# A change to a kernel

A Trainium2 kernel in raw Bass. Each change is traced through the code before it is run; then its result is given, and at the end why.

## The inputs

From the reference program:

~~~python
D_MODEL = 1024
BATCH = 1
SEQ = 2048
DEPTH = 1
D_MIX = D_MODEL
HEAD_DIM = 64
W_A = D_MIX // 4
W_B = D_MIX // 4
W_C = D_MIX - W_A - W_B
N_HEADS_A = W_A // HEAD_DIM
N_Q_HEADS = W_C // HEAD_DIM
GQA_GROUP = 4
N_KV_HEADS = N_Q_HEADS // GQA_GROUP
KV_W = N_KV_HEADS * HEAD_DIM
CHUNK = 128
CONV_WIDTH = 31
CONV_PAD = CONV_WIDTH // 2
WINDOW = 128
BLOCK = 128
N_BUCKETS = 32
MAX_DISTANCE = 128
LN_EPS = 1e-5
NEG_INF = -1e30
DEEPNORM_ALPHA = (2 * DEPTH) ** 0.25
DEEPNORM_BETA = (8 * DEPTH) ** -0.25
SPLITS = (W_A, W_A, W_A,
          W_B, W_B, W_B,
          W_C, KV_W, KV_W, W_C)
D_IN = 3 * W_A + 3 * W_B + 2 * W_C + 2 * KV_W
ATTN_WIDTH = 3 * D_MODEL // 4
N_ATTN_HEADS = ATTN_WIDTH // HEAD_DIM
CONV_WIDTH_2 = D_MODEL - ATTN_WIDTH
MIX_WIDTH = ATTN_WIDTH + CONV_WIDTH_2
IN_WIDTH = 4 * ATTN_WIDTH + 4 * CONV_WIDTH_2
CONV_K = 3
DILATED_PATTERNS = ((128, 1), (512, 4), (2048, 16))
ROPE_THETA = 10000.0
NORM_EPS = 1e-6
_drawn_inputs = setup_inputs
def setup_inputs(seed=0):
    out = dict(first_inputs(seed))
    for name, value in second_inputs(seed + 1).items():
        if name != "x":
            out[name + "_2"] = value
    return out
def setup_inputs(seed=0):
    import zlib
    import numpy as np
    out = dict(_drawn_inputs(seed))
    spreads = {}
    factors = {'gmlp_ln_g': 7.308,
     'gmlp_ln_b': 8.0,
     'b_spatial': 3.601,
     'conv_b': 8.0,
     'conv_ln_g': 6.17,
     'conv_ln_b': 8.0,
     'attn_sink': 64.0,
     'rel_bias': 3.238,
     'norm_pre_g_2': 3.735,
     'norm_post_g_2': 46.444}
    for name, (base, spread) in spreads.items():
        noise = np.random.default_rng([zlib.crc32(name.encode()), seed]).standard_normal(out[name].shape)
        drawn = base * np.exp(spread * noise) if base else spread * noise
        out[name] = __import__('jax').numpy.asarray(drawn.astype(out[name].dtype))
    for name, factor in factors.items():
        out[name] = (out[name] * factor).astype(out[name].dtype)
    return out
~~~

## The kernel

This version passes the check below. Parts that the changes do not touch are left out, as marked.

~~~python
import concourse.bass as bass
from concourse import mybir
F32 = mybir.dt.float32
FR = mybir.dt.float32r
FH = mybir.dt.float16
BF = mybir.dt.bfloat16
ALU = mybir.AluOpType
ACT = mybir.ActivationFunctionType
S, D = 2048, 1024
NT = S // 128
NEG = -1e30
LN_EPS = 1e-5
RMS_EPS = 1e-6
DEEPNORM = 2 ** 0.25
PATTERNS = (1, 4, 16)
PSCALE = 1024.0
# ... lines 17 to 35 left out
    def wait(self, *after):
        for sem, n in flat(after):
            if self.seen.get(sem, 0) < n:
                self.seen[sem] = n
                self.eng.wait_ge(sem.h, n)
    def do(self, fn, *after, sem=None, by=1):
        self.wait(*after)
        ins = fn(self.eng)
        if sem is None:
            return None
        ins.then_inc(sem.h, by)
        return sem.bump(by)
class Ring:
    def __init__(self, bufs, sems=None):
        self.bufs, self.sems = bufs, sems
        self.free = [[] for _ in bufs]
        self.i = -1
    def take(self):
        self.i = (self.i + 1) % len(self.bufs)
        free, self.free[self.i] = self.free[self.i], []
        return self.i, self.bufs[self.i], free
def two_block_program(nc, A, out, ctx, stack):
    pe, act, dve, pool, sp = (Queue(e) for e in (nc.tensor, nc.scalar, nc.vector, nc.gpsimd, nc.sync))
    queues = (pe, act, dve, pool, sp)
    sems = []
# ... lines 61 to 64 left out
    def scratch(name, shape, dt=F32):
        return nc.dram_tensor("scr_" + name, shape, dt, kind="Internal").ap()
    def f(ap):
        return ap.bitcast(F32)
    p_tr, p_mm, p_s, p_pt, p_o = (sem("pe_" + n) for n in ("tr", "mm", "s", "pt", "o"))
    a_ev, a_hi, a_ex, a_pt = (sem("act_" + n) for n in ("ev", "hi", "ex", "pt"))
    d_st, d_ev, d_lo, d_mx, d_nm, d_pt, d_cv = (sem("dve_" + n) for n in ("st", "ev", "lo", "mx", "nm", "pt", "cv"))
    g_pw, g_w, g_el = (sem("pool_" + n) for n in ("pw", "w", "el"))
    m_const = sem("dma_const")
    slot_sems = {}
    def slots(name, n):
        if name not in slot_sems:
            slot_sems[name] = [sem(f"dma_{name}{i}") for i in range(n)]
        return slot_sems[name]
    marked = {}
    def phase_end():
        new = [(s, s.n) for s in sems if s.n > marked.get(s, 0)]
# ... lines 82 to 85 left out
    def sb(name, shape, dt=F32, scope=ctx):
        return scope.enter_context(nc.sbuf_tensor(name, shape, dt))
    banks = [ctx.enter_context(nc.psum_tensor(f"bank{i}", [128, 512], F32)) for i in range(8)]
    bank_free = [[] for _ in range(8)]
    class Banks:
        def __init__(self, ids):
            self.ids, self.i = ids, -1
        def take(self):
            self.i = (self.i + 1) % len(self.ids)
            b = self.ids[self.i]
            free, bank_free[b] = bank_free[b], []
            return b, banks[b], free
    def copy_hi(q):
        return (lambda e, o, i: e.activation(o, i, ACT.Copy)) if q is act else (lambda e, o, i: e.tensor_copy(o, i))
    ident = sb("ident", [128, 128])
    sink = sb("sink", [128, 8])
# ... lines 102 to 113 left out
    for dst, src in (
        (ident[:], A["c_ident"]),
        (sink[:], A["attn_sink"].partition_broadcast(128).rearrange("p a h -> p (a h)")),
        (gT[:], A["ln_in_g"].rearrange("(t p) -> p t", p=128)),
        (bT[:], A["ln_in_b"].rearrange("(t p) -> p t", p=128)),
        (g2T[:], A["norm_pre_g_2"].rearrange("(t p) -> p t", p=128)),
# ... lines 120 to 191 left out
        def __init__(self, tag, scope, w, n=2, width=256):
# ... lines 193 to 196 left out
        def load(self, cols, hi=None, lo=None):
            i, raw, free = self.raw.take()
            at = 0
            for c, n in cols:
                t = sp.do(lambda e, raw=raw, at=at, c=c, n=n: e.dma_start(raw[:, :, at:at + n], self.w[:, :, c:c + n]),
                          free, sem=self.raw.sems[i], by=16)
                at += n
            j = None
            hfree = []
            if hi is None:
                j, hb, hfree = self.hi.take()
                hi, lo = hb[:], self.lo[j][:]
            t_h = pool.do(lambda e, raw=raw, hi=hi: e.tensor_copy(hi, raw[:]), t, hfree, sem=g_w)
            t_l = pool.do(lambda e, raw=raw, hi=hi, lo=lo: e.tensor_tensor(lo, raw[:], f(hi), ALU.subtract), t_h, sem=g_w)
            self.raw.free[i] = [t_l]
            return j, hi, lo, t_l
# ... lines 213 to 221 left out
    class Dense:
        def __init__(self, weights, xh, xl, bk):
            self.w, self.xh, self.xl, self.bk, self.loaded = weights, xh, xl, bk, []
        def load(self, chunk):
            self.loaded.append((chunk, self.w.load(chunk[0])))
        def group(self, chunk, w, g, ready=None):
            (cols, kind, evacuate), (j, wh, wl, t_w) = chunk, w
            xh, xl = self.xh, self.xl
            pe.wait(t_w, ready)
            steps = {"f": ("f0", "f1"), "n": ("n0", "n1"), "fv": ("f0", "v")}[kind]
            for step in steps:
                b, bank, bfree = self.bk.take()
                pe.wait(bfree)
                if step[0] == "f":
                    u = int(step[1])
                    fs, ss = slice(128 * u, 128 * u + 128), slice(512 * g, 512 * g + 512)
                    t = products(bank[:], lambda k: (wh[:, k, fs], wl[:, k, fs]), lambda k: (xh[:, k, ss], xl[:, k, ss]), 8, p_mm)
                    i = 4 * u + g
                elif step[0] == "n":
                    i = 2 * g + int(step[1])
                    for u in range(2):
                        ss = slice(256 * i + 128 * u, 256 * i + 128 * u + 128)
                        t = products(bank[:, 256 * u:256 * u + 256], lambda k: (xh[:, k, ss], xl[:, k, ss]),
                                     lambda k: (wh[:, k, :], wl[:, k, :]), 8, p_mm)
                else:
                    i = 4 + g
                    for u in range(4):
                        ss = slice(512 * g + 128 * u, 512 * g + 128 * u + 128)
                        t = products(bank[:, 128 * u:128 * u + 128], lambda k: (xh[:, k, ss], xl[:, k, ss]),
                                     lambda k: (wh[:, k, 128:256], wl[:, k, 128:256]), 8, p_mm)
                bank_free[b] = flat_list(evacuate(bank, i, t))
                self.w.hi.free[j] = [t]
        def run(self, chunks, then=None):
# ... lines 255 to 257 left out
            for n, c in enumerate(chunks):
                if n + 1 < len(order):
                    self.load(order[n + 1])
                chunk, w = self.loaded.pop(0)
# ... lines 262 to 264 left out
        def run_with_norm(self, norm, first, then):
            for c in first:
                self.load(c)
            norm.scale(0)
            for g in range(4):
# ... lines 270 to 279 stand in the diff
        def __init__(self, tag, scope, n=3, t=2):
            self.f = Ring([sb(f"{tag}s{i}", [128, 512], scope=scope) for i in range(n)], slots("sf", 4))
            self.h = Ring([sb(f"{tag}sh{i}", [128, 512], FR, scope=scope) for i in range(2)], slots("sh", 2))
            self.l = Ring([sb(f"{tag}sl{i}", [128, 512], FR, scope=scope) for i in range(2)], slots("sl", 2))
            self.t = Ring([sb(f"{tag}st{i}", [128, 512], scope=scope) for i in range(t)])
        def store(self, ring, i, buf, dst, src, after):
            t = sp.do(lambda e: e.dma_start(dst, src), after, sem=ring.sems[i], by=16)
# ... lines 287 to 289 left out
        def plain(self, dst_of, func, scale=1.0):
            def evacuate(bank, i, t):
                j, buf, free = self.f.take()
                t1 = act.do(lambda e: e.activation(buf[:], bank[:], func, scale=scale), t, free, sem=a_ev)
# ... lines 294 to 297 left out
        def silu2(self, dst_of):
            def evacuate(bank, i, t):
# ... lines 300 to 302 left out
                t2 = dve.do(lambda e: e.scalar_tensor_tensor(buf[:], tb[:], 1.0, bank[:], ALU.add, ALU.mult), t1, free, sem=d_ev)
# ... lines 304 to 308 left out
        def split(self, src, scale, t, hi_dst, lo_dst, shape=None):
# ... lines 310 to 344 left out
    qh, ql = scratch("qh", [512, S]), scratch("ql", [512, S])
    kh, kl = scratch("kh", [128, S]), scratch("kl", [128, S])
# ... lines 347 to 398 left out
                        t1 = act.do(lambda e: e.activation(ain[:, cols], bank[:], ACT.Copy, scale=0.5), t, conv_state["free"], sem=a_ev)
# ... lines 400 to 439 left out
    with stack() as s1:
# ... lines 441 to 458 left out
                def load(i, dst, src):
                    return sp.do(lambda e: e.dma_start(dst, src), sem=ld[i], by=16)
# ... lines 461 to 528 left out
        with stack() as sc:
            bias = sb("bias", [128, 8, 384], scope=sc)
            with stack() as s2:
# ... lines 532 to 543 left out
                t4 = pe.do(lambda e, bank=bank: e.matmul(bank[0:8, :], relb[:], oneh[:], start=True, stop=True), bfree, t1, t2, sem=p_mm)
                t5 = dve.do(lambda e, bank=bank: e.tensor_tensor(tt[:], bank[0:8, :], mrow[:], ALU.add), t4, t3, sem=d_ev)
                bank_free[b] = [t5]
                t6 = sp.do(lambda e: e.dma_start(toep, tt[:]), t5, sem=ld[3], by=16)
                for h in range(8):
                    src = bass.AP(toep.tensor, h * 512, [[1, 128], [1, 384]])
                    t7 = sp.do(lambda e, src=src, h=h: e.dma_start(brev[:, h, :], src), t6, sem=ld[4], by=16)
                for h in range(8):
                    b, bank, bfree = bk.take()
                    t8 = pe.do(lambda e, h=h, bank=bank: e.matmul(bank[:, 0:384], flip[:], brev[:, h, :], start=True, stop=True), bfree, t7, t_fl, sem=p_mm)
                    t9 = act.do(lambda e, h=h, bank=bank: e.activation(bias[:, h, :], bank[:, 0:384], ACT.Copy, scale=-1.0), t8, sem=a_ev)
                    bank_free[b] = [t9]
                phase_end()
            kT = [sb(f"kT{n}", [128, S], FR, scope=sc) for n in ("A", "B", "l")]
# ... lines 558 to 569 stand in the diff
            t_k = sp.do(lambda e: e.dma_start(f(kT[2][:]), kl), sem=ld[0], by=16)
# ... lines 571 to 642 stand in the diff
                                                      m_[:, 3, :].unsqueeze(2).to_broadcast([128, 8, 64]), ALU.mult), t4, t, sem=d_ev)
                bank_free[b] = [t5]
                mx.free[qs["mxi"]] = [t5]
                i, g, gfree = qs["gate"]
# ... lines 647 to 683 stand in the diff
            wl_ = sb(f"{tag}L", [128, 8, D], FR, scope=scope)
            raw = Ring([sb(f"{tag}R{i}", [128, 8, 256], scope=scope) for i in range(2)], slots("w", 2))
            wv = w.rearrange("(t p) n -> p t n", p=128)
            toks = []
            for c in range(4):
                i, r, free = raw.take()
                cs = slice(256 * c, 256 * c + 256)
                t = sp.do(lambda e, r=r, cs=cs: e.dma_start(r[:], wv[:, :, cs]), free, sem=raw.sems[i], by=16)
                t1 = act.do(lambda e, r=r, cs=cs: e.activation(wh_[:, :, cs], r[:], ACT.Copy), t, sem=a_hi)
                t2 = dve.do(lambda e, r=r, cs=cs: e.tensor_tensor(wl_[:, :, cs], r[:], f(wh_[:, :, cs]), ALU.subtract), t1, sem=d_lo)
# ... lines 694 to 745 left out
                    t_n = pool.do(lambda e, xb=xb: e.tensor_tensor(xb[:], xb[:], bc["pb"][:], ALU.add), t_n, sem=g_el)
# ... lines 747 to 751 left out
    k2h, k2l = scratch("k2h", [768, S]), scratch("k2l", [768, S])
    v23 = scratch("v23", [S, 12 * 192], BF)
    sg2 = scratch("sg2", [S, 768])
    c2h, c2l = scratch("c2h", [256, S]), scratch("c2l", [256, S])
    part = [[scratch(f"part{i}_{j}", [S, 132]) for j in range(6)] for i in range(3)]
    y2 = scratch("y2", [S, 768])
    with stack() as sc:
# ... lines 759 to 773 left out
        with stack() as s2:
            stg = Stage("s2", s2, n=0)
            cosT = sb("cosT", [128, S], scope=s2)
# ... lines 777 to 780 left out
            t_cs = sp.do(lambda e: e.dma_start(cosT[:], A["c_cos"]), sem=ld[0], by=16)
            t_cs = sp.do(lambda e: e.dma_start(sinT[:], A["c_sin"]), sem=ld[0], by=16)
            rbk = Banks([6, 7])
            rope_todo = []
            def rope_flush():
                while rope_todo:
                    (k, qb, t1, dh, dl, r, c) = rope_todo.pop(0)
                    rb, rbank, rfree = rbk.take()
                    t2 = pe.do(lambda e: e.matmul(rbank[:], rotm[:], qb[:], start=True, stop=True), t1, rfree, t_rot, sem=p_mm)
# ... lines 790 to 796 stand in the diff
            def rope_evac(dh, dl, r0, scale):
                def evacuate(bank, i, t):
                    r, c = r0 + 128 * (i // 4), 512 * (i % 4)
                    rope_flush()
                    k, qb, qfree = qf.take()
                    t1 = act.do(lambda e: e.activation(qb[:], bank[:], ACT.Copy, scale=scale), t, qfree, sem=a_ev)
# ... lines 803 to 815 left out
        with stack() as s2:
# ... lines 817 to 829 left out
                        state[i] = act.do(lambda e: e.activation(uin[:, cols], bank[:], ACT.Copy), t, cs["free"], sem=a_ev)
# ... lines 831 to 841 left out
            def bg_chunk(c):
                state = {}
                def evacuate(bank, i, t):
# ... lines 845 to 849 left out
                    k, tb, tfree = stg.t.take()
                    t1 = act.do(lambda e: e.activation(tb[:], bank[:], ACT.Tanh, scale=0.5), t, tfree, sem=a_ev)
                    t2 = dve.do(lambda e: e.scalar_tensor_tensor(tb[:], tb[:], 1.0, bank[:], ALU.add, ALU.mult), t1, sem=d_cv)
                    t3 = dve.do(lambda e: e.scalar_tensor_tensor(tb[:], tb[:], 0.5, acc[:, cols], ALU.mult, ALU.mult), t2, state[i - 4], sem=d_cv)
                    t4 = stg.split(tb[:], 1.0, t3, c2h[128 * c:128 * c + 128, cols], c2l[128 * c:128 * c + 128, cols])
# ... lines 855 to 858 left out
            gates = [([(G2 + 256 * c, 256)], "n", stg.silu2(nat(sg2, 256 * c))) for c in range(3)]
            chunks = [hc0, ([(B2, 128), (GC2, 128)], "f", bg_chunk(0)), gates[0],
                      ([(H2 + 128, 128), (C2 + 128, 128)], "f", hc_chunk(1)), ([(B2 + 128, 128), (GC2 + 128, 128)], "f", bg_chunk(1)),
                      *gates[1:]]
# ... lines 863 to 877 stand in the diff
        t_mask = sp.do(lambda e: e.dma_start(mask2[:], A["c_mask2"]), sem=ld[0], by=16)
        yo = slots("yo", 1)
        sbk, tbk, obk = Banks([0, 1, 2, 3]), Banks([4, 5]), Banks([6, 7])
        def load_pair(j):
            i, buf, free = qk.take()
            for hh in range(2):
                rows = slice(128 * j + 64 * hh, 128 * j + 64 * hh + 64)
                for r in range(2):
# ... lines 886 to 892 stand in the diff
            v = x.rearrange("(b p r) c -> r p b c", p=128, r=d)
            if d == 16:
                yield slice(0, 16), x.rearrange("(p r) c -> p r c", r=16)[:, :, c:c + n]
            else:
                for r in range(d):
                    yield slice(r * nb, r * nb + nb), v[r][:, :, c:c + n]
        def load_values(j, d):
            i, buf, free = vr.take()
            for gs, view in rows_of(v23, d, 384 * j, 384):
                t = sp.do(lambda e: e.dma_start(buf[:, gs, :], view), free, sem=vr.sems[i], by=16)
            return (i, buf, t)
        def scores2(un):
            j, d, g, pair, val, o = un
            nb = NT // d
            r, b = g // nb, g % nb
            nk = 2 if b else 1
            w = 128 * nk
# ... lines 910 to 967 stand in the diff
                    pc = slice(w * hh + 128 * c, w * hh + 128 * c + 128)
                    for m, (a, part_) in enumerate(((ph, 0), (ph, 1), (ph, 2), (pl, 0), (pl, 1))):
                        vc = slice(192 * hh + 64 * part_, 192 * hh + 64 * part_ + 64)
                        first, last = c == 0 and m == 0, c == nk - 1 and m == 4
                        t = pe.do(lambda e: e.matmul(dst, a[:, pc], vt[:, v0 + c, vc], start=first, stop=last), sem=p_o if last and hh else None)
            pth.free[i] = [t]
            if g % 4 == 3:
                t5 = act.do(lambda e, buf=o["buf"]: e.activation(buf[:, g - 3:g + 1, 0:128], bank[:].rearrange("p (g c) -> p g c", g=4), ACT.Copy),
                            t, o["free"], sem=a_ev)
                bank_free[bnk] = [t5]
            if g == 15:
# ... lines 979 to 1046 stand in the diff
            oi, obuf, ofree = ob.take()
# ... lines 1048 to 1063 stand in the diff
        yn = Ring([sb(f"yn{i}", [128, 4, 768], scope=sc) for i in range(2)], slots("yn", 2))
        yt2 = Ring([[sb(f"y2t{n}{i}", [128, 8, 512], FR, scope=sc) for n in "hl"] for i in range(2)], slots("y2", 2))
        pg = sb("pg2", [128, D], scope=sc)
        xr = Ring([sb(f"x2r{i}", [128, D], scope=sc) for i in range(2)], slots("xr", 2))
        yo_ = Ring([sb(f"yo{i}", [128, D], scope=sc) for i in range(2)], slots("out", 2))
# ... lines 1069 to 1071 left out
        tbk, mbk = Banks([0, 1]), Banks([2, 3, 4, 5, 6, 7])
        def turn(g):
            i, yb, free = yn.take()
            t_y = sp.do(lambda e: e.dma_start(yb[:], y2[512 * g:512 * g + 512, :].rearrange("(t p) c -> p t c", p=128)), free, sem=yn.sems[i], by=16)
# ... lines 1076 to 1079 left out
            for k in range(6):
# ... lines 1081 to 1086 left out
                t2 = dve.do(lambda e, k=k, bank=bank: e.tensor_tensor(ytl[:, k, :], bank[:], f(yth[:, k, :]), ALU.subtract), t1, sem=d_lo)
# ... lines 1088 to 1166 left out
~~~

## The check

Each version is built for the chip and then run in the instruction-level simulator with its race detector on. The run must end, and the outputs must be finite and agree with the reference within bounds. A version can fail by a data race, a semaphore race, a deadlock, NaN or inf, wrong values, a read of memory that it has not written, or a refusal by the build. The simulator fills memory that was never written with NaN and refuses most reads of bytes that still belong to an earlier tile.

## Change 1, to the kernel above

~~~diff
--- before.py
+++ after.py
@@ -270,10 +270,12 @@
                 t = norm.turn(g, self.bk)
                 if g < 3:
                     norm.scale(g + 1)
-                for chunk, w in self.loaded[:2]:
-                    self.group(chunk, w, g, t)
+                pair = self.loaded[:2]
+                self.group(*pair[0], g, t)
+                if g == 3:
+                    self.load(then)
+                self.group(*pair[1], g, t)
             self.loaded = self.loaded[2:]
-            self.load(then)
     def flat_list(x):
         return list(flat(x if isinstance(x, list) else [x]))
     class Stage:
@@ -558,12 +560,12 @@
             vt = sb("vt", [128, NT, 2 * 192], BF, scope=sc)
             nsink = sb("nsink", [128, 8], scope=sc)
             qring = Ring([[sb(f"qT{n}{i}", [128, 4, 512], FR, scope=sc) for n in "AB"] for i in range(2)], slots("q", 2))
-            gring = Ring([sb(f"cg{i}", [128, 512], scope=sc) for i in range(2)], slots("cg", 2))
-            smr = Ring([sb(f"sm{i}", [128, 384], scope=sc) for i in range(4)])
-            pr = Ring([sb(f"pr{i}", [128, 384], scope=sc) for i in range(4)])
+            gring = Ring([sb(f"cg{i}", [128, 512], scope=sc) for i in range(3)], slots("cg", 3))
+            smr = Ring([sb(f"sm{i}", [128, 384], scope=sc) for i in range(3)])
+            pr = Ring([sb(f"pr{i}", [128, 384], scope=sc) for i in range(5)])
             pth = Ring([sb(f"pth{i}", [128, 384], FH, scope=sc) for i in range(4)])
             ptl = [sb(f"ptl{i}", [128, 384], FH, scope=sc) for i in range(4)]
-            mx = Ring([sb(f"mx{i}", [128, 5, 8], scope=sc) for i in range(2)])
+            mx = Ring([sb(f"mx{i}", [128, 5, 8], scope=sc) for i in range(3)])
             for g in range(2):
                 for r in range(2):
                     sp.do(lambda e: e.dma_start(f(kT[g][64 * r:64 * r + 64, :]), kh[64 * g:64 * g + 64, :]), sem=ld[0], by=16)
@@ -571,72 +573,75 @@
             t_v = sp.do(lambda e: e.dma_start(vt[:], v3.rearrange("(t p) c -> p t c", p=128)), sem=ld[1], by=16)
             t_ns = dve.do(lambda e: e.tensor_scalar(nsink[:], sink[:], -1.0, None, ALU.mult), sem=d_nm)
             sbk, tbk, obk = Banks([0, 1, 2, 3]), Banks([4, 5]), Banks([6, 7])
-            pend = []
-            qs = None
-            def scores(n, j, qs):
+            def scores(n, h, qs):
                 lo_t, hi_t = max(n - 1, 0), min(n + 2, NT)
                 w = 128 * (hi_t - lo_t)
                 off = 128 * (lo_t - n + 1)
-                qq, t_q = qs["buf"], qs["t"]
-                bs_ = [sbk.take() for _ in range(2)]
-                pe.wait(t_q, t_k, bs_[0][2], bs_[1][2])
+                hh, j = h // 4, h % 4
+                q, pp = qs["buf"][hh], slice(64 * hh, 64 * hh + 64)
+                b, bank, bfree = sbk.take()
+                pe.wait(qs["t"], t_k, bfree)
                 qc, kc = slice(128 * (n % 4), 128 * (n % 4) + 128), slice(128 * lo_t, 128 * lo_t + w)
-                ts = []
-                for hh in range(2):
-                    pp, bank = slice(64 * hh, 64 * hh + 64), bs_[hh][1]
-                    pe.do(lambda e: e.matmul(bank[:, 0:w], qq[hh][:, j, qc], kT[hh][:, kc], start=True, stop=False))
-                    ts.append(pe.do(lambda e: e.matmul(bank[:, 0:w], qq[hh][pp, j, qc], kT[2][pp, kc], start=False, stop=True), sem=p_s))
-                qs["last"] = ts[1]
+                pe.do(lambda e: e.matmul(bank[:, 0:w], q[:, j, qc], kT[hh][:, kc], start=True, stop=False))
+                t = pe.do(lambda e: e.matmul(bank[:, 0:w], q[pp, j, qc], kT[2][pp, kc], start=False, stop=True), sem=p_s)
+                qs["last"] = t
                 m_ = qs["mx"]
-                out_ = []
-                for hh in range(2):
-                    h = j + 4 * hh
-                    b, bank, _ = bs_[hh]
-                    i, sm, free = smr.take()
-                    t2 = dve.do(lambda e: e.tensor_tensor_reduce(
-                        sm[:, 0:w], bank[:, 0:w], bias[:, h, off:off + w], 1.0, nsink[:, h:h + 1], ALU.add, ALU.min, m_[:, 0, h:h + 1]),
-                        ts[hh], t_ns, free, qs["mxfree"], sem=d_mx)
-                    bank_free[b] = [t2]
-                    k, pb, pfree = pr.take()
-                    t4 = act.do(lambda e: e.activation(
-                        pb[:, 0:w], sm[:, 0:w], ACT.Exp, bias=m_[:, 0, h:h + 1], scale=-1.0, accum_out=m_[:, 2, h:h + 1]),
-                        t2, pfree, qs["mxfree"], sem=a_ex)
-                    smr.free[i] = [t4]
-                    out_.append((n, h, lo_t, hi_t, w, k, pb, t4, qs))
-                return out_
-            def weigh(n, h, lo_t, hi_t, w, k, pb, t4, qs):
+                i, sm, free = smr.take()
+                t2 = dve.do(lambda e: e.tensor_tensor_reduce(
+                    sm[:, 0:w], bank[:, 0:w], bias[:, h, off:off + w], 1.0, nsink[:, h:h + 1], ALU.add, ALU.min, m_[:, 0, h:h + 1]),
+                    t, t_ns, free, qs["mxfree"], sem=d_mx)
+                bank_free[b] = [t2]
+                return {"n": n, "h": h, "t0": lo_t, "nk": hi_t - lo_t, "w": w, "qs": qs, "sm": (i, sm), "t_sm": t2}
+            def exps(u):
+                w, h, qs, (i, sm) = u["w"], u["h"], u["qs"], u["sm"]
+                m_ = qs["mx"]
+                k, pb, pfree = pr.take()
+                t = act.do(lambda e: e.activation(
+                    pb[:, 0:w], sm[:, 0:w], ACT.Exp, bias=m_[:, 0, h:h + 1], scale=-1.0, accum_out=m_[:, 2, h:h + 1]),
+                    u["t_sm"], pfree, qs["mxfree"], sem=a_ex)
+                smr.free[i] = [t]
+                u["p"], u["t_p"] = (k, pb), t
+                if h == 7:
+                    qs["t_ex"] = t
+                    t1 = dve.do(lambda e: e.tensor_tensor(m_[:, 3, :], sink[:], m_[:, 0, :], ALU.add), u["t_sm"], sem=d_nm)
+                    qs["t_sink"] = act.do(lambda e: e.activation(m_[:, 4, :], m_[:, 3, :], ACT.Exp), t1, sem=a_ev)
+            def turn1(u):
+                w, (k, pb) = u["w"], u["p"]
                 b, bank, bfree = tbk.take()
-                pe.wait(bfree, t4)
-                for c in range(hi_t - lo_t):
-                    t = pe.do(lambda e, c=c, bank=bank: e.transpose(bank[:, 128 * c:128 * c + 128], pb[:, 128 * c:128 * c + 128], ident[:]),
-                              sem=p_pt if c == hi_t - lo_t - 1 else None)
+                pe.wait(bfree, u["t_p"])
+                for c in range(u["nk"]):
+                    t = pe.do(lambda e: e.transpose(bank[:, 128 * c:128 * c + 128], pb[:, 128 * c:128 * c + 128], ident[:]),
+                              sem=p_pt if c == u["nk"] - 1 else None)
                 pr.free[k] = [t]
                 i, ph, pfree = pth.take()
+                u["t_h"] = act.do(lambda e: e.activation(ph[:, 0:w], bank[:, 0:w], ACT.Copy, scale=PSCALE), t, pfree, sem=a_pt)
+                u["ph"], u["tb"] = (i, ph), (b, bank)
+            def rest1(u):
+                w, (i, ph), (b, bank) = u["w"], u["ph"], u["tb"]
                 pl = ptl[i]
-                t1 = act.do(lambda e: e.activation(ph[:, 0:w], bank[:, 0:w], ACT.Copy, scale=PSCALE), t, pfree, sem=a_pt)
-                t2 = dve.do(lambda e: e.scalar_tensor_tensor(pl[:, 0:w], bank[:, 0:w], PSCALE, ph[:, 0:w], ALU.mult, ALU.subtract), t1, sem=d_pt)
-                bank_free[b] = [t2]
-                return (n, h, lo_t, hi_t, i, ph, pl, t1, t2, qs)
-            def gather(n, h, lo_t, hi_t, i, ph, pl, t1, t2, qs):
+                u["t_l"] = dve.do(lambda e: e.scalar_tensor_tensor(pl[:, 0:w], bank[:, 0:w], PSCALE, ph[:, 0:w], ALU.mult, ALU.subtract),
+                                  u["t_h"], sem=d_pt)
+                bank_free[b] = [u["t_l"]]
+            def gather(u):
+                h, qs, (i, ph) = u["h"], u["qs"], u["ph"]
+                pl = ptl[i]
+                if h == 0:
+                    qs["obank"] = obk.take()
                 dst = qs["obank"][1][:, 64 * h:64 * h + 64]
-                pe.wait(t1, t2, t_v, qs["obank"][2])
-                for c in range(hi_t - lo_t):
+                pe.wait(u["t_h"], u["t_l"], t_v, qs["obank"][2])
+                for c in range(u["nk"]):
                     pc = slice(128 * c, 128 * c + 128)
                     for m, (a, part) in enumerate(((ph, 0), (ph, 1), (ph, 2), (pl, 0), (pl, 1))):
                         v0 = 192 * (h // 4) + 64 * part
-                        last = c == hi_t - lo_t - 1 and m == 4
-                        t = pe.do(lambda e: e.matmul(dst, a[:, pc], vt[:, lo_t + c, v0:v0 + 64], start=(c == 0 and m == 0), stop=last),
+                        last = c == u["nk"] - 1 and m == 4
+                        t = pe.do(lambda e: e.matmul(dst, a[:, pc], vt[:, u["t0"] + c, v0:v0 + 64], start=(c == 0 and m == 0), stop=last),
                                   sem=p_o if last else None)
                 pth.free[i] = [t]
-                qs["heads"] += 1
-                if qs["heads"] == 8:
-                    finish(n, t, qs)
+                if h == 7:
+                    finish(u["n"], t, qs)
             def finish(n, t, qs):
                 m_, b, bank = qs["mx"], *qs["obank"][:2]
-                t_ex = (a_ex, qs["ex"])
-                t1 = dve.do(lambda e: e.tensor_tensor(m_[:, 3, :], sink[:], m_[:, 0, :], ALU.add), sem=d_nm)
-                t2 = act.do(lambda e: e.activation(m_[:, 4, :], m_[:, 3, :], ACT.Exp), t1, sem=a_ev)
-                t3 = dve.do(lambda e: e.tensor_tensor(m_[:, 2, :], m_[:, 2, :], m_[:, 4, :], ALU.add), t2, t_ex, sem=d_nm)
+                t3 = dve.do(lambda e: e.tensor_tensor(m_[:, 2, :], m_[:, 2, :], m_[:, 4, :], ALU.add), qs["t_sink"], qs["t_ex"], sem=d_nm)
                 t4 = dve.do(lambda e: e.reciprocal(m_[:, 3, :], m_[:, 2, :]), t3, sem=d_nm)
                 yv = Y[:, n, 512:1024].rearrange("p (h d) -> p h d", h=8)
                 t5 = dve.do(lambda e: e.tensor_tensor(yv, bank[:].rearrange("p (h d) -> p h d", h=8),
@@ -647,37 +652,44 @@
                 t6 = dve.do(lambda e: e.scalar_tensor_tensor(Y[:, n, 512:1024], Y[:, n, 512:1024], 0.5 / PSCALE, g[:], ALU.mult, ALU.mult),
                             t5, qs["t_gate"], sem=d_ev)
                 gring.free[i] = [t6]
-            stage1, stage2 = [], []
+            flight = []
             def step(new):
-                nonlocal stage1, stage2
-                for u_ in stage2:
-                    gather(*u_)
-                stage2 = [weigh(*u_) for u_ in stage1]
-                stage1 = new
-            qbuf = None
+                flight.insert(0, scores(*new) if new else None)
+                old = flight[3] if len(flight) > 3 else None
+                if old:
+                    turn1(old)
+                if flight[0]:
+                    exps(flight[0])
+                if old:
+                    rest1(old)
+                if len(flight) > 5:
+                    done = flight.pop()
+                    if done:
+                        gather(done)
+            def load_queries(g):
+                i, buf, free = qring.take()
+                cols = slice(512 * g, 512 * g + 512)
+                for hh in range(2):
+                    for r in range(2):
+                        src = (qh, ql)[hh ^ r][:, cols].rearrange("(j h p) s -> h p j s", h=2, p=64)[hh]
+                        t_q = sp.do(lambda e: e.dma_start(f(buf[hh][64 * r:64 * r + 64, :, :]), src), free, sem=qring.sems[i], by=16)
+                return (i, buf, t_q)
+            next_q = load_queries(0)
             for n in range(NT):
                 if n % 4 == 0:
-                    if qbuf is not None:
-                        qring.free[qbuf[0]] = [last_s]
-                    i, buf, free = qring.take()
-                    cols = slice(512 * (n // 4), 512 * (n // 4) + 512)
-                    for hh in range(2):
-                        for r in range(2):
-                            src = (qh, ql)[hh ^ r][:, cols].rearrange("(j h p) s -> h p j s", h=2, p=64)[hh]
-                            t_q = sp.do(lambda e: e.dma_start(f(buf[hh][64 * r:64 * r + 64, :, :]), src), free, sem=qring.sems[i], by=16)
-                    qbuf = (i, buf, t_q)
+                    qbuf = next_q
+                if n % 4 == 1 and n < 13:
+                    next_q = load_queries(n // 4 + 1)
                 mi, m_, mfree = mx.take()
                 gi = gring.take()
                 t_gate = sp.do(lambda e, n=n, g=gi[1]: e.dma_start(g[:], scg[128 * n:128 * n + 128, :]), gi[2], sem=gring.sems[gi[0]], by=16)
-                qs = {"buf": qbuf[1], "t": qbuf[2], "mx": m_, "mxi": mi, "mxfree": mfree, "gate": gi, "t_gate": t_gate,
-                      "obank": obk.take(), "heads": 0}
-                for j in range(4):
-                    new = scores(n, j, qs)
-                    qs["ex"] = a_ex.n
-                    step(new)
-                last_s = qs["last"]
-            step([])
-            step([])
+                qs = {"buf": qbuf[1], "t": qbuf[2], "mx": m_, "mxi": mi, "mxfree": mfree, "gate": gi, "t_gate": t_gate}
+                for h in range(8):
+                    step((n, h, qs))
+                if n % 4 == 3:
+                    qring.free[qbuf[0]] = [qs["last"]]
+            for _ in range(5):
+                step(None)
             phase_end()
         def split_weights(tag, scope, w):
             wh_ = sb(f"{tag}H", [128, 8, D], FR, scope=scope)
@@ -790,7 +802,7 @@
                     m, tb, tfree = stg.t.take()
                     t3 = dve.do(lambda e: e.tensor_tensor(tb[:], rbank[:], sinT[:, c:c + 512], ALU.mult), t2, tfree, t_cs, sem=d_ev)
                     bank_free[rb] = [t3]
-                    t4 = pool.do(lambda e: e.tensor_tensor(qb[:], qb[:], cosT[:, c:c + 512], ALU.mult), t2, t_cs, sem=g_el)
+                    t4 = dve.do(lambda e: e.tensor_tensor(qb[:], qb[:], cosT[:, c:c + 512], ALU.mult), t2, t_cs, sem=d_ev)
                     t5 = dve.do(lambda e: e.tensor_tensor(qb[:], qb[:], tb[:], ALU.add), t3, t4, sem=d_ev)
                     stg.t.free[m] = [t5]
                     qf.free[k] = [stg.split(qb[:], 1.0, t5, dh[r:r + 128, c:c + 512], dl[r:r + 128, c:c + 512])]
@@ -863,15 +875,15 @@
             mm.run(chunks)
             phase_end()
     with stack() as sc:
-        qk = Ring([[sb(f"qk{n}{i}", [128, S], FR, scope=sc) for n in ("qA", "qB", "kA", "kB", "kl")] for i in range(2)], slots("qk", 2))
+        qk = Ring([[sb(f"qk{n}{i}", [128, S], FR, scope=sc) for n in ("qA", "qB", "kA", "kB", "lA", "lB")] for i in range(2)], slots("qk", 2))
         vr = Ring([sb(f"v2{i}", [128, 16, 384], BF, scope=sc) for i in range(2)], slots("v2", 2))
         ob = Ring([sb(f"ob{i}", [128, 16, 132], scope=sc) for i in range(2)], slots("ob", 2))
-        smr = Ring([sb(f"s2m{i}", [128, 256], scope=sc) for i in range(4)])
-        pr = Ring([sb(f"p2r{i}", [128, 2, 256], scope=sc) for i in range(2)])
-        pth = Ring([sb(f"p2h{i}", [128, 512], FH, scope=sc) for i in range(2)])
-        ptl = [sb(f"p2l{i}", [128, 512], FH, scope=sc) for i in range(2)]
-        cm = Ring([sb("cm", [128, 8, 3, 132], scope=sc)], slots("cm", 1))
-        gt = Ring([sb("gt", [128, 8, 128], scope=sc)], slots("gt", 1))
+        smr = Ring([sb(f"s2m{i}", [128, 2, 256], scope=sc) for i in range(3)])
+        pr = Ring([sb(f"p2r{i}", [128, 2, 256], scope=sc) for i in range(5)])
+        pth = Ring([sb(f"p2h{i}", [128, 512], FH, scope=sc) for i in range(4)])
+        ptl = [sb(f"p2l{i}", [128, 512], FH, scope=sc) for i in range(4)]
+        cm = Ring([sb(f"cm{i}", [128, 8, 3, 132], scope=sc) for i in range(2)], slots("cm", 2))
+        gt = Ring([sb(f"gt{i}", [128, 8, 128], scope=sc) for i in range(2)], slots("gt", 2))
         sm4 = sb("sm4", [128, 4, 8, 2], scope=sc)
         ct = sb("ct", [128, 3, 8, 2], scope=sc)
         mask2 = sb("mask2", [128, 256], scope=sc)
@@ -886,7 +898,7 @@
                     half = slice(64 * r, 64 * r + 64)
                     sp.do(lambda e: e.dma_start(f(buf[hh][half, :]), (q2h, q2l)[hh ^ r][rows, :]), free, sem=qk.sems[i], by=16)
                     sp.do(lambda e: e.dma_start(f(buf[2 + hh][half, :]), k2h[rows, :]), sem=qk.sems[i], by=16)
-            t = sp.do(lambda e: e.dma_start(f(buf[4][:]), k2l[128 * j:128 * j + 128, :]), sem=qk.sems[i], by=16)
+                    t = sp.do(lambda e: e.dma_start(f(buf[4 + hh][half, :]), k2l[rows, :]), sem=qk.sems[i], by=16)
             return (i, buf, t)
         def rows_of(x, d, c, n):
             nb = NT // d
@@ -910,58 +922,60 @@
             qi, buf, t_q = pair
             q0, k0 = r + d * 128 * b, r + d * 128 * (b - nk + 1)
             qc, kc = slice(q0, q0 + d * 127 + 1, d), slice(k0, k0 + d * (w - 1) + 1, d)
-            bs_ = [sbk.take() for _ in range(2)]
-            pe.wait(t_q, bs_[0][2], bs_[1][2])
-            ts = []
+            bnk, bank, bfree = sbk.take()
+            pe.wait(t_q, bfree)
             for hh in range(2):
-                pp, bank = slice(64 * hh, 64 * hh + 64), bs_[hh][1]
-                pe.do(lambda e: e.matmul(bank[:, 0:w], buf[hh][:, qc], buf[2 + hh][:, kc], start=True, stop=False))
-                ts.append(pe.do(lambda e: e.matmul(bank[:, 0:w], buf[hh][pp, qc], buf[4][pp, kc], start=False, stop=True), sem=p_s))
-            o["last_s"] = ts[1]
-            t2s = []
-            sms = []
+                dst = bank[:, 256 * hh:256 * hh + w]
+                pe.do(lambda e: e.matmul(dst, buf[hh][:, qc], buf[2 + hh][:, kc], start=True, stop=False))
+                t = pe.do(lambda e: e.matmul(dst, buf[hh][:, qc], buf[4 + hh][:, kc], start=False, stop=True), sem=p_s if hh else None)
+            o["last_s"] = t
+            i, sm, free = smr.take()
             for hh in range(2):
-                bnk, bank, _ = bs_[hh]
-                i, sm, free = smr.take()
                 t2 = dve.do(lambda e: e.tensor_tensor_reduce(
-                    sm[:, 0:w], bank[:, 0:w], mask2[:, 256 - w:256], 1.0, -NEG, ALU.add, ALU.min, o["buf"][:, g, 128 + hh:129 + hh]),
-                    ts[hh], free, o["free"], t_mask, sem=d_mx)
-                bank_free[bnk] = [t2]
-                t2s.append(t2)
-                sms.append((i, sm))
+                    sm[:, hh, 0:w], bank[:, 256 * hh:256 * hh + w], mask2[:, 256 - w:256], 1.0, -NEG, ALU.add, ALU.min,
+                    o["buf"][:, g, 128 + hh:129 + hh]), t, free, o["free"], t_mask, sem=d_mx)
+            bank_free[bnk] = [t2]
+            return {"un": un, "nk": nk, "w": w, "sm": (i, sm), "t_sm": t2}
+        def exps2(u):
+            g, o = u["un"][2], u["un"][5]
+            i, sm = u["sm"]
             k, pb, pfree = pr.take()
+            w = u["w"]
             for hh in range(2):
-                i, sm = sms[hh]
-                t4 = act.do(lambda e: e.activation(
-                    pb[:, hh, 0:w], sm[:, 0:w], ACT.Exp, bias=o["buf"][:, g, 128 + hh:129 + hh], scale=-1.0,
-                    accum_out=o["buf"][:, g, 130 + hh:131 + hh]),
-                    t2s[hh], pfree, o["free"], sem=a_ex)
-                smr.free[i] = [t4]
-            return (un, nk, w, k, pb, t4)
-        def weigh2(un, nk, w, k, pb, t4):
+                t = act.do(lambda e: e.activation(
+                    pb[:, hh, 0:w], sm[:, hh, 0:w], ACT.Exp, bias=o["buf"][:, g, 128 + hh:129 + hh], scale=-1.0,
+                    accum_out=o["buf"][:, g, 130 + hh:131 + hh]), u["t_sm"], pfree, o["free"], sem=a_ex)
+            smr.free[i] = [t]
+            u["p"], u["t_p"] = (k, pb), t
+        def turn2(u):
+            nk, w = u["nk"], u["w"]
+            k, pb = u["p"]
             b, bank, bfree = tbk.take()
-            pe.wait(bfree, t4)
+            pe.wait(bfree, u["t_p"])
             for hh in range(2):
                 for c in range(nk):
-                    t = pe.do(lambda e, c=c, hh=hh: e.transpose(bank[:, w * hh + 128 * c:w * hh + 128 * c + 128],
-                                                               pb[:, hh, 128 * c:128 * c + 128], ident[:]),
+                    t = pe.do(lambda e: e.transpose(bank[:, w * hh + 128 * c:w * hh + 128 * c + 128], pb[:, hh, 128 * c:128 * c + 128], ident[:]),
                               sem=p_pt if (hh, c) == (1, nk - 1) else None)
             pr.free[k] = [t]
             i, ph, pfree = pth.take()
+            u["t_h"] = act.do(lambda e: e.activation(ph[:, 0:2 * w], bank[:, 0:2 * w], ACT.Copy, scale=PSCALE), t, pfree, sem=a_pt)
+            u["ph"], u["tb"] = (i, ph), (b, bank)
+        def rest2(u):
+            w, (i, ph), (b, bank) = u["w"], u["ph"], u["tb"]
             pl = ptl[i]
-            t1 = act.do(lambda e: e.activation(ph[:, 0:2 * w], bank[:, 0:2 * w], ACT.Copy, scale=PSCALE), t, pfree, sem=a_pt)
-            t2 = dve.do(lambda e: e.scalar_tensor_tensor(pl[:, 0:2 * w], bank[:, 0:2 * w], PSCALE, ph[:, 0:2 * w], ALU.mult, ALU.subtract), t1, sem=d_pt)
-            bank_free[b] = [t2]
-            return (un, nk, w, i, ph, pl, t2)
-        def gather2(un, nk, w, i, ph, pl, t2):
-            j, d, g, pair, val, o = un
+            u["t_l"] = dve.do(lambda e: e.scalar_tensor_tensor(pl[:, 0:2 * w], bank[:, 0:2 * w], PSCALE, ph[:, 0:2 * w], ALU.mult, ALU.subtract),
+                              u["t_h"], sem=d_pt)
+            bank_free[b] = [u["t_l"]]
+        def gather2(u):
+            j, d, g, pair, val, o = u["un"]
+            nk, w, (i, ph) = u["nk"], u["w"], u["ph"]
+            pl = ptl[i]
             vi, vt, t_v = val
-            b0 = (g % (NT // d)) - nk + 1
-            v0 = (g // (NT // d)) * (NT // d) + b0
+            v0 = (g // (NT // d)) * (NT // d) + (g % (NT // d)) - nk + 1
             if g % 4 == 0:
                 o["obank"] = obk.take()
             bnk, bank, bfree = o["obank"]
-            pe.wait(t2, t_v, bfree)
+            pe.wait(u["t_h"], u["t_l"], t_v, bfree)
             for hh in range(2):
                 dst = bank[:, 128 * (g % 4) + 64 * hh:128 * (g % 4) + 64 * hh + 64]
                 for c in range(nk):
@@ -979,68 +993,83 @@
                 vr.free[vi] = [t]
                 toks = []
                 for gs, view in rows_of(part[PATTERNS.index(d)][j], d, 0, 132):
-                    toks.append(sp.do(lambda e, gs=gs, view=view, buf=o["buf"]: e.dma_start(view, buf[:, gs, :]), t5, (d_mx, d_mx.n), (a_ex, a_ex.n),
-                                      sem=ob.sems[o["i"]], by=16))
+                    toks.append(sp.do(lambda e: e.dma_start(view, o["buf"][:, gs, :]), t5, (d_mx, d_mx.n), (a_ex, a_ex.n), sem=ob.sems[o["i"]], by=16))
                 ob.free[o["i"]] = [toks[-1]]
                 pair_done[j].append(toks[-1])
                 if d == 16:
                     qk.free[pair[0]] = [o["last_s"]]
-                    combine(j)
+                    combining.extend([combine(j, 0), combine(j, 1)])
         pair_done = [[] for _ in range(6)]
-        def combine(j):
-            for half in range(2):
-                combine_half(j, half)
-        def combine_half(j, half):
-            if True:
-                i, c, free = cm.take()
-                rows = slice(1024 * half, 1024 * half + 1024)
-                for n in range(3):
-                    t_c = sp.do(lambda e, n=n: e.dma_start(c[:, :, n, :], part[n][j][rows, :].rearrange("(t p) c -> p t c", p=128)),
-                                free, pair_done[j], sem=cm.sems[i], by=16)
-                k, g, gfree = gt.take()
-                t_g = sp.do(lambda e: e.dma_start(g[:], sg2[rows, 128 * j:128 * j + 128].rearrange("(t p) c -> p t c", p=128)),
-                            gfree, sem=gt.sems[k], by=16)
-                m = [c[:, :, n, 128:130] for n in range(3)]
-                den = [c[:, :, n, 130:132] for n in range(3)]
-                M, E = sm4[:, 3], [sm4[:, n] for n in range(3)]
-                t = dve.do(lambda e: e.tensor_tensor(M, m[0], m[1], ALU.min), t_c, combine_free, sem=d_st)
-                t = dve.do(lambda e: e.tensor_tensor(M, M, m[2], ALU.min), t, sem=d_st)
-                for n in range(3):
-                    t1 = dve.do(lambda e, n=n: e.tensor_tensor(E[n], M, m[n], ALU.subtract), t, sem=d_st)
-                t = act.do(lambda e: e.activation(sm4[:, 0:3], sm4[:, 0:3], ACT.Exp), t1, sem=a_ev)
-                for n in range(3):
-                    t1 = dve.do(lambda e, n=n: e.tensor_tensor(ct[:, n], E[n], den[n], ALU.mult), t, combine_free, sem=d_st)
-                t = dve.do(lambda e: e.tensor_tensor(M, ct[:, 0], ct[:, 1], ALU.add), t1, sem=d_st)
-                t = dve.do(lambda e: e.tensor_tensor(M, M, ct[:, 2], ALU.add), t, sem=d_st)
-                t = dve.do(lambda e: e.reciprocal(M, M), t, sem=d_st)
-                for n in range(3):
-                    t1 = dve.do(lambda e, n=n: e.tensor_tensor(ct[:, n], E[n], M, ALU.mult), t, sem=d_st)
-                tm = []
-                for n in range(3):
-                    N = c[:, :, n, 0:128].rearrange("p t (h d) -> p t h d", h=2)
-                    for hh in range(2):
-                        tm.append(pool.do(lambda e, N=N, n=n, hh=hh: e.tensor_tensor(
-                            N[:, :, hh, :], N[:, :, hh, :], ct[:, n, :, hh:hh + 1].to_broadcast([128, 8, 64]), ALU.mult), t1, sem=g_el))
-                O = [c[:, :, n, 0:128] for n in range(3)]
-                t = pool.do(lambda e: e.tensor_tensor(O[0], O[0], O[1], ALU.add), tm, sem=g_el)
-                t = pool.do(lambda e: e.tensor_tensor(O[0], O[0], O[2], ALU.add), t, sem=g_el)
-                t = dve.do(lambda e: e.scalar_tensor_tensor(g[:], O[0], 0.5 / PSCALE, g[:], ALU.mult, ALU.mult), t, t_g, sem=d_ev)
-                combine_free[:] = [t, tm]
-                cm.free[i] = [t]
-                gt.free[k] = [sp.do(lambda e: e.dma_start(y2[rows, 128 * j:128 * j + 128].rearrange("(t p) c -> p t c", p=128), g[:]),
-                                    t, sem=yo[0], by=16)]
+        combining = []
+        def combine(j, half):
+            i, c, free = cm.take()
+            rows = slice(1024 * half, 1024 * half + 1024)
+            for n in range(3):
+                t_c = sp.do(lambda e: e.dma_start(c[:, :, n, :], part[n][j][rows, :].rearrange("(t p) c -> p t c", p=128)),
+                            free, pair_done[j], sem=cm.sems[i], by=16)
+            k, g, gfree = gt.take()
+            t_g = sp.do(lambda e: e.dma_start(g[:], sg2[rows, 128 * j:128 * j + 128].rearrange("(t p) c -> p t c", p=128)),
+                        gfree, sem=gt.sems[k], by=16)
+            m = [c[:, :, n, 128:130] for n in range(3)]
+            den = [c[:, :, n, 130:132] for n in range(3)]
+            M, E = sm4[:, 3], [sm4[:, n] for n in range(3)]
+            for _ in range(4):
+                yield
+            t = dve.do(lambda e: e.tensor_tensor(M, m[0], m[1], ALU.min), t_c, combine_free, sem=d_st)
+            t = dve.do(lambda e: e.tensor_tensor(M, M, m[2], ALU.min), t, sem=d_st)
+            for n in range(3):
+                t1 = dve.do(lambda e: e.tensor_tensor(E[n], M, m[n], ALU.subtract), t, sem=d_st)
+            yield
+            t = act.do(lambda e: e.activation(sm4[:, 0:3], sm4[:, 0:3], ACT.Exp), t1, sem=a_ev)
+            yield
+            for n in range(3):
+                t1 = dve.do(lambda e: e.tensor_tensor(ct[:, n], E[n], den[n], ALU.mult), t, combine_free, sem=d_st)
+            t = dve.do(lambda e: e.tensor_tensor(M, ct[:, 0], ct[:, 1], ALU.add), t1, sem=d_st)
+            t = dve.do(lambda e: e.tensor_tensor(M, M, ct[:, 2], ALU.add), t, sem=d_st)
+            t = dve.do(lambda e: e.reciprocal(M, M), t, sem=d_st)
+            t = dve.do(lambda e: e.tensor_scalar(M, M, 0.5 / PSCALE, None, ALU.mult), t, sem=d_st)
+            for n in range(3):
+                t1 = dve.do(lambda e: e.tensor_tensor(ct[:, n], E[n], M, ALU.mult), t, sem=d_st)
+            yield
+            tm = []
+            for n in range(3):
+                N = c[:, :, n, 0:128].rearrange("p t (h d) -> p t h d", h=2)
+                for hh in range(2):
+                    tm.append(pool.do(lambda e: e.tensor_tensor(
+                        N[:, :, hh, :], N[:, :, hh, :], ct[:, n, :, hh:hh + 1].to_broadcast([128, 8, 64]), ALU.mult), t1, sem=g_el))
+            O = [c[:, :, n, 0:128] for n in range(3)]
+            t = pool.do(lambda e: e.tensor_tensor(O[0], O[0], O[1], ALU.add), tm, sem=g_el)
+            t = pool.do(lambda e: e.tensor_tensor(O[0], O[0], O[2], ALU.add), t, sem=g_el)
+            t = pool.do(lambda e: e.tensor_tensor(g[:], O[0], g[:], ALU.mult), t, t_g, sem=g_el)
+            combine_free[:] = [t]
+            cm.free[i] = [t]
+            for _ in range(8):
+                yield
+            gt.free[k] = [sp.do(lambda e: e.dma_start(y2[rows, 128 * j:128 * j + 128].rearrange("(t p) c -> p t c", p=128), g[:]),
+                                t, sem=yo[0], by=16)]
         combine_free = []
-        units = []
-        for j in range(6):
-            for d in PATTERNS:
-                units.append((j, d))
-        st1, st2 = [], []
+        def combine_on():
+            if combining:
+                try:
+                    next(combining[0])
+                except StopIteration:
+                    combining.pop(0)
+        flight = []
         def step2(new):
-            nonlocal st1, st2
-            for u_ in st2:
-                gather2(*u_)
-            st2 = [weigh2(*u_) for u_ in st1]
-            st1 = new
+            flight.insert(0, scores2(new) if new else None)
+            old = flight[3] if len(flight) > 3 else None
+            if old:
+                turn2(old)
+            if flight[0]:
+                exps2(flight[0])
+            if old:
+                rest2(old)
+            if len(flight) > 5:
+                done = flight.pop()
+                if done:
+                    gather2(done)
+            combine_on()
+        units = [(j, d) for j in range(6) for d in PATTERNS]
         pair = load_pair(0)
         val = load_values(0, 1)
         for n, (j, d) in enumerate(units):
@@ -1048,16 +1077,18 @@
             o = {"i": oi, "buf": obuf, "free": ofree}
             nxt = None
             for g in range(16):
-                step2([scores2((j, d, g, pair, val, o))])
-                if g == 3 and n + 1 < len(units):
+                step2((j, d, g, pair, val, o))
+                if g == 6 and n + 1 < len(units):
                     nxt = load_values(*units[n + 1])
-                if g == 3 and d == 1 and j + 1 < 6:
+                if g == 6 and d == 1 and j + 1 < 6:
                     next_pair = load_pair(j + 1)
             val = nxt
             if d == 16 and j + 1 < 6:
                 pair = next_pair
-        step2([])
-        step2([])
+        for _ in range(5):
+            step2(None)
+        while combining:
+            combine_on()
         phase_end()
     with stack() as sc:
         wh_, wl_, t_w = split_weights("wp", sc, A["w_out_2"])
~~~

### Trace

**Step 1. Hunks in order.**
- `run_with_norm`: at g = 3 `self.load(then)` moves between the two groups. It touches the weight rings `raw` and `hi`.
- First attention: `gring` 2→3 (slots "cg"), `smr` 4→3, `pr` 4→5, `mx` 2→3. One head per step, with a `flight` list five deep. The sink work moves into `exps`, and query loads move ahead.
- `rope_flush`: `t4` moves from Pool/`g_el` to DVE/`d_ev`.
- Second attention buffers: `qk` gets lA and lB, `smr` 3, `pr` 5, `pth`/`ptl` 4, `cm` and `gt` 1→2.
- `load_pair` issues 12 DMAs instead of 9. `scores2` puts both heads in one bank. `exps2`, `turn2`, `rest2` and `gather2` are split.
- `combine` becomes a generator driven by `combine_on`. Its final product moves to Pool, and the y2 store comes eight turns later on `yo[0]`.
- The main loop prefetches at g = 6.

**Step 2. The weight load.** Does `load(then)` overwrite weights that `pair[1]` needs? `hi` has two slots. The third take returns `pair[0]`'s slot. `group(*pair[0], 3, t)` has just set `self.w.hi.free[j] = [t]`, and Pool waits on it through `hfree`. `pair` was captured before the append, and `self.loaded[2:]` leaves exactly `then`. Closed by that `hfree` wait.

**Step 3. First attention, ring depths.** Unit s is scored at step s, transposed at s+3 (`flight[3]`) and gathered at s+5 (the pop at length 6).
- `smr` is taken and freed in one step.
- `pr` is taken at s, freed at s+3 and retaken at s+5.
- `pth` is taken at s+3, freed at s+5 and retaken at s+7.
- `tbk` is taken and freed in step s+3, and `sbk` in step s.
- `mx` and `gring` for block n are freed at step 8n+12 and retaken at 8n+24.
- `obk` is taken only at h = 0 in `gather`.

Every retake therefore finds its token recorded.

**Step 4. First attention, queries.** Loads are issued at n = 0, 1, 5 and 9, into slots 0, 1, 0, 1. The n = 5 load finds `qring.free[0] = [qs["last"]]` from n = 3, and the n = 9 load finds the one from n = 7. Blocks 4, 8 and 12 each receive `next_q`. No load is missing.

**Step 5. The softmax sum.** Is `m_[:, 3, :]` safe? At h = 7 DVE writes it after `u["t_sm"]`, the newest `d_mx` value, so all eight minima are in. ACT reads it after `t1`. `finish` waits on `qs["t_sink"]` and `qs["t_ex"]` before adding, and the reciprocal into slot 3 waits on `t3`. Reuse of the `mx` slot is covered by `mxfree` on both DVE and ACT. In `scores`, for hh = 1 the rows 64–127 of `q` hold qh (`hh ^ r` = 0), which matches kl rows 64–127. These hold.

**Step 6. Rope.** The DVE `t4` writes `qb` after `t2`, the matmul that read it. `t5` waits on both `t3` and `t4`. Both inputs are SBUF tiles that start at partition 0. Legal and ordered.

**Step 7. Space in the second attention.** Bytes per partition:
- qk 98304, vr 24576, ob 16896, smr 6144, pr 10240.
- pth 4096, ptl 4096, cm 25344, gt 8192, sm4 256, ct 192, mask2 1024.

The sum is 199360. The Trainium skill's SBUF page gives about 208 KiB usable, which leaves about 13,400 for the constants. Those are partly left out; the printed ones are small (ident 512, sink 32).

**Step 8. `scores2` in one bank.** Does head 1's `start=True` damage head 0? By the PSUM page it clears bits and not data, and head 0's group has already stopped. DVE waits on `p_s` from hh = 1, after both. The lo product now contracts qh and ql against kl loaded in both halves, which is numerically sound. `t` in `load_pair` is the last of 12 increments on one semaphore. Clean.

**Step 9. Prefetch timing.** For unit n, `load_values` runs after step 16n+6. The slot's previous user, n−1, set `vr.free` at step 16(n−1)+20 = 16n+4. `load_pair` for j+1 runs at 48j+6, and `qk.free` was set at 48j+4. `ob` for unit n was freed at 16n−12. All tokens exist.

**Step 10. `combine`, engine side.** The generators run one after another: 15 yields, so 16 turns each, the first over steps 52–67 and the second over 68–83. `combine_free` is the Pool product. It follows all `ct` reads and, transitively, the DVE and ACT reads of `sm4`. `cm.free` is the same token. The Pool product waits on `t_g`. The compute chain is ordered.

**Step 11. `combine`, the store.** Does one semaphore still serve now that `gt` has two slots? The lines are `yo = slots("yo", 1)` and `gt.free[k] = [sp.do(... e.dma_start(y2[...], g[:]), t, sem=yo[0], by=16)]`.
- combine(0,0): gt slot 0, store S0, token (yo, 16).
- combine(0,1): gt slot 1, whose `gfree` is empty, store S1, token (yo, 32).
- combine(1,0): gt slot 0, whose load waits for yo ≥ 16.

Before the change there was one `gt` slot, so the load before S1 made SP wait for S0, and only one store was in flight. Now, is anything between S0 and S1 a wait for S0? SP waits there on `cm` free (empty), `pair_done[0]` (already in `seen`), `gfree` (empty), the attention's own loads and stores, and Pool's `t`. None of these depends on yo. No wait on yo therefore stands between S0 and S1.

**Step 12. Does SP's issue order rescue it?** The DMA page says that completion is not FIFO per issuing engine, and that two DMAs sharing one semaphore can meet a lower threshold with mixed increments. By the time SP reaches the wait for 16, S1 is issued. If both are in flight, eight engine increments from S0 and eight from S1 could satisfy it. That wait alone would then not show S0's read of that buffer complete before the new load of `g` into slot 0. It recurs: combine(1,1) waits for 32 with S2 already issued, and so on through j = 5. `seen[yo]` is 0 before the first such wait, so the wait really is emitted.

**Step 13. Is it the same elsewhere?** `ob`, `cm`, `gt` loads, `qk` and `vr` use one semaphore per slot, and the `ld` tokens printed are waited at their last value. On slot a of `ob`, `pair_done[0]` includes an intermediate value, but the reuse of that buffer had already ordered the earlier stores before the later ones. `yo` alone is shared by two live slots.

**Step 14. Weighing.** The pipelines, the ring depths and the arithmetic hold up. The one doubt is the wait on `yo[0]` at an intermediate value, which S0 and S1 could jointly meet if both were in flight. It is likely structural and present on every schedule, since no wait on yo stands between the two stores. The semaphore race should be reported at about combine(1,0). Wrong values would need an unlucky timing. The forecast is a semaphore race.

Verdict before the run: it fails with a semaphore race (chance of passing: 9 in 100).

### Result

The version passed the check.

## Why change 1 passed

A near version failed with a data race:

~~~text
PsumBankConflict: PSUM bank conflict (core 0): DVE READ(bank0) and the earlier PE WRITE(bank0) both use PSUM bank 0, partitions 0-31, and nothing orders them: the earlier instruction is PE instruction #11514 and engine DVE is only synchronized with PE instructions through #11513.
Prior Instruction I-18795 :  PE Matmult out=[dt.float32@bank0_set+256:[[512, 128], [1, 256]]] in=[dt.float32r@qkkA0_set:[[2048, 128], [1, 256]], dt.float32r@qkqA0_set+128:[[2048, 128], [1, 128]]] start_tensor_calc=True stop_tensor_calc=False tile_size=(128, 128) tile_position=(0, 0) 
[cut]
~~~

From that version to this one (the hunks that bear on the fault; 2 others are left out):

~~~diff
--- before.py
+++ after.py
@@ -890,6 +890,5 @@
         t_mask = sp.do(lambda e: e.dma_start(mask2[:], A["c_mask2"]), sem=ld[0], by=16)
         yo = slots("yo", 1)
-        tbk, obk = Banks([4, 5]), Banks([6, 7])
-        sslot = Ring([[banks[2 * (i // 2) + hh][:, 256 * (i % 2):256 * (i % 2) + 256] for hh in range(2)] for i in range(4)])
+        sbk, tbk, obk = Banks([0, 1, 2, 3]), Banks([4, 5]), Banks([6, 7])
         def load_pair(j):
             i, buf, free = qk.take()
@@ -924,17 +923,17 @@
             q0, k0 = r + d * 128 * b, r + d * 128 * (b - nk + 1)
             qc, kc = slice(q0, q0 + d * 127 + 1, d), slice(k0, k0 + d * (w - 1) + 1, d)
-            k, slot, bfree = sslot.take()
+            bnk, bank, bfree = sbk.take()
             pe.wait(t_q, bfree)
             for hh in range(2):
-                pp, dst = slice(64 * hh, 64 * hh + 64), slot[hh][:, 0:w]
+                dst = bank[:, 256 * hh:256 * hh + w]
                 pe.do(lambda e: e.matmul(dst, buf[hh][:, qc], buf[2 + hh][:, kc], start=True, stop=False))
-                t = pe.do(lambda e: e.matmul(dst, buf[hh][pp, qc], buf[4][pp, kc], start=False, stop=True), sem=p_s if hh else None)
+                t = pe.do(lambda e: e.matmul(dst, buf[hh][:, qc], buf[4 + hh][:, kc], start=False, stop=True), sem=p_s if hh else None)
             o["last_s"] = t
             i, sm, free = smr.take()
             for hh in range(2):
                 t2 = dve.do(lambda e: e.tensor_tensor_reduce(
-                    sm[:, hh, 0:w], slot[hh][:, 0:w], mask2[:, 256 - w:256], 1.0, -NEG, ALU.add, ALU.min,
+                    sm[:, hh, 0:w], bank[:, 256 * hh:256 * hh + w], mask2[:, 256 - w:256], 1.0, -NEG, ALU.add, ALU.min,
                     o["buf"][:, g, 128 + hh:129 + hh]), t, free, o["free"], t_mask, sem=d_mx)
-            sslot.free[k] = [t2]
+            bank_free[bnk] = [t2]
             return {"un": un, "nk": nk, "w": w, "sm": (i, sm), "t_sm": t2}
         def exps2(u):
~~~

The riskiest place is `scores2`, where TensorE runs ahead of the DVE minimum. Each unit now takes a whole bank. `bnk, bank, bfree = sbk.take()` gives it, both heads write `bank[:, 256 * hh:256 * hh + w]`, DVE waits for the head 1 token `t`, and `bank_free[bnk] = [t2]` releases the bank after both reads. Four banks rotate, and reuse passes `pe.wait(t_q, bfree)`.

The near version's `sslot` put slots 0 and 1 in the two halves of banks 0 and 1, each with its own free list. The message names I-18795, writing `bank0_set+256` from `qkqA0_set+128`: that is g = 1, head 0, in slot 1. The DVE read of bank 0 is likely unit g = 0's minimum. DVE was synchronized only through #11513, and the write is #11514. Different columns do not help: the PSUM page guards by bank × quadrant, and the message applies the same rule.

Because both heads now share a bank, the low product uses all 128 rows, `buf[hh][:, qc], buf[4 + hh][:, kc]`. The former `pp` halves would have been different row tiles in one bank, which the PSUM page forbids concurrently. That mixture was not run. The printed rings retake a slot only after its token is recorded, and the space sum recounts to 199360 bytes.

The trace in hindsight. Step 12 decided wrongly. It took `sem=yo[0], by=16`, shared by two `gt` slots, as something the detector must report. Its counts recount correctly: tokens 16 and 32, the second store at step 83, the next load about step 100. The DMA page does describe the mixed-increment hazard for DMAs in flight together. But the trace assumed, unchecked, that this checker models it for stores on one queue. The run reported nothing; why is not shown. Step 14 called the fault structural and present on every schedule, yet the page requires both stores in flight. The second store is issued 16 steps after the first, and overlap was not shown, so the probability given was too firm. The passing version still has that wait, and the pass does not settle it for a chip.

Step 8 was right on ordering but stopped at `start=True` and the `p_s` wait. It did not ask whether another unit or another row tile could enter the bank. `sbk.take()` with `bank_free[bnk] = [t2]`, and the full-row `buf[4 + hh][:, kc]`, answer both.

To carry over. When score tiles are repacked in PSUM, check that everything in one bank and quadrant is released by one token after its last reader, and that matmuls of one tiling mode sharing the bank and quadrant, with nothing between them that orders them, use one row tile. Where two DMA stores share a semaphore and a wait takes an intermediate value, establish whether both can be in flight.
